# A change to a kernel

A Trainium2 kernel in Tile. Each change is traced through the code before it is run; then its result is given, and at the end why.

## The inputs

From the reference program:

~~~python
D_MODEL = 2048
BATCH = 1
SEQ = 256
DEPTH = 2
N_META = 16
GRID_W = 64
GLA_HEADS = 4
GLA_DK = 128
GLA_DV = 256
GLA_RANK = 16
GLA_TAU = 16.0
GLA_CHUNK = 64
NA_HEADS = 16
NA_DH = 64
NA_WIN_H = 8
NA_WIN_W = 16
NA_QB = 16
NA_KB = 32
D_FF = 4 * D_MODEL
DEEPNORM_ALPHA = (2 * DEPTH) ** 0.25
DEEPNORM_BETA = (8 * DEPTH) ** -0.25
LN_EPS = 1e-5
MIX_WIDTH = GLA_HEADS * GLA_DV + NA_HEADS * NA_DH
PROJ_SIZES = (GLA_HEADS * GLA_DK, GLA_HEADS * GLA_DK, GLA_HEADS * GLA_DV, GLA_HEADS * GLA_DV,
              2 * GLA_RANK, NA_HEADS * NA_DH, NA_HEADS * NA_DH, NA_HEADS * NA_DH)
kernel_name = "hybrid_gla_natten_deepnorm_encoder"
_drawn_inputs = setup_inputs
def setup_inputs(seed: int = 0) -> dict:
    key = jax.random.key(seed)
    ks = jax.random.split(key, 14)
    nrm = jax.random.normal
    f32 = jnp.float32
    p_total = sum(PROJ_SIZES)
    return {
        "x": nrm(ks[0], (BATCH, SEQ, D_MODEL), f32),
        "meta": nrm(ks[1], (N_META, D_MODEL), f32),
        "w_in": nrm(ks[2], (DEPTH, D_MODEL, p_total), f32) * D_MODEL ** -0.5,
        "gla_w_up": nrm(ks[3], (DEPTH, 2, GLA_RANK, GLA_HEADS * GLA_DK), f32) * GLA_RANK ** -0.5,
        "gla_b_up": 0.1 * nrm(ks[4], (DEPTH, 2, GLA_HEADS * GLA_DK), f32),
        "gla_norm_w": 1.0 + 0.02 * nrm(ks[5], (DEPTH, GLA_DV), f32),
        "na_rel_bias": 0.1 * nrm(ks[6], (DEPTH, NA_HEADS, 2 * NA_WIN_H - 1, 2 * NA_WIN_W - 1), f32),
        "w_out": nrm(ks[7], (DEPTH, MIX_WIDTH, D_MODEL), f32) * (MIX_WIDTH ** -0.5 * DEEPNORM_BETA),
        "ln1_w": 1.0 + 0.02 * nrm(ks[8], (DEPTH, D_MODEL), f32),
        "ln1_b": 0.02 * nrm(ks[9], (DEPTH, D_MODEL), f32),
        "w_ff1": nrm(ks[10], (DEPTH, D_MODEL, D_FF), f32) * D_MODEL ** -0.5,
        "w_ff2": nrm(ks[11], (DEPTH, D_FF, D_MODEL), f32) * (D_FF ** -0.5 * DEEPNORM_BETA),
        "ln2_w": 1.0 + 0.02 * nrm(ks[12], (DEPTH, D_MODEL), f32),
        "ln2_b": 0.02 * nrm(ks[13], (DEPTH, D_MODEL), f32),
    }
def setup_inputs(seed=0):
    import zlib
    import numpy as np
    out = dict(_drawn_inputs(seed))
    spreads = {}
    factors = {'gla_b_up': 6.293, 'gla_norm_w': 8.0, 'na_rel_bias': 8.0}
    for name, (base, spread) in spreads.items():
        noise = np.random.default_rng([zlib.crc32(name.encode()), seed]).standard_normal(out[name].shape)
        drawn = base * np.exp(spread * noise) if base else spread * noise
        out[name] = __import__('jax').numpy.asarray(drawn.astype(out[name].dtype))
    for name, factor in factors.items():
        out[name] = (out[name] * factor).astype(out[name].dtype)
    return out
~~~

## The kernel

This version passes the check below.

~~~python
from collections import deque
from contextlib import ExitStack
import concourse.bass as bass
import concourse.tile as tile
from concourse import mybir
F32 = mybir.dt.float32
F32R = mybir.dt.float32r
U8 = mybir.dt.uint8
AF = mybir.ActivationFunctionType
ALU = mybir.AluOpType
PSUM = bass.MemoryType.PSUM
P = 128
D = 2048
DC = D // P
T = 256
NM = 16
L = T + NM
DEPTH = 2
ROWS, GW = 4, 64
GH, GDK, GDV = 4, 128, 256
NAH, NAD = 16, 64
WIN_H, WIN_W = 8, 16
FFC = 64
WB = 1024
LRK = 98
KORDER = list(range(8, 16)) + list(range(8))
NK2 = 48
NKEY = P + NK2
ALPHA = (2 * DEPTH) ** 0.25
EPS = 1e-5
TAU = 16.0
NEG = -1e30
class Trunk:
    def __init__(self, ctx, tc, ins, out):
        self.ctx, self.tc, self.nc = ctx, tc, tc.nc
        self.i, self.out = ins, out
        self.bg, self.fg, self.credit = deque(), deque(), 0
        self.x = [None] * DC
        pool = lambda name, **k: ctx.enter_context(tc.tile_pool(name=name, **k))
        self.cp = pool("const", bufs=1)
        self.xp = pool("xhl", bufs=1)
        self.yp = pool("yhl", bufs=1)
        self.wp = pool("wst", bufs=3)
        self.pm = pool("pm", bufs=4, space=PSUM)
        self.pb = pool("pb", bufs=4, space=PSUM)
    def bank(self):
        return self.pb.tile([P, 512], F32, name="bg", tag="bg")
    def consts(self):
        nc, c = self.nc, self.cp
        t = lambda n, s, d=F32: c.tile(s, d, name=n, tag=n)
        self.vec = t("vec", [P, DEPTH, 66])
        nc.sync.dma_start(self.vec, self.i["vec"].rearrange("l p v -> p l v"))
        self.ident = t("ident", [P, P])
        nc.sync.dma_start(self.ident, self.i["ident"])
        self.sel = t("sel", [LRK, 2])
        nc.sync.dma_start(self.sel, self.i["sel"])
        self.qmask = t("qmask", [NM, NK2])
        nc.sync.dma_start(self.qmask, self.i["qmask"])
        self.mask = t("mask", [P, 7, P], U8)
        raw = self.wp.tile([P, WB], F32, name="raw", tag="raw")[:, :7 * P].rearrange("p (l c) -> p l c", l=7)
        nc.sync.dma_start(raw, self.i["mask"])
        nc.gpsimd.tensor_copy(self.mask, raw)
        self.ones = {}
        for n in (GDV, 4 * P, D):
            self.ones[n] = t(f"ones{n}", [P, P])
            nc.gpsimd.memset(self.ones[n], 1.0 / n)
        self.eps = t("eps", [P, 1])
        nc.gpsimd.memset(self.eps, EPS)
        self.one = t("one", [P, 1])
        nc.gpsimd.memset(self.one, 1.0)
    @staticmethod
    def step(q, n):
        while n > 0 and q:
            try:
                next(q[0])
                n -= 1
            except StopIteration:
                q.popleft()
    def pump(self, fg, bg):
        self.step(self.fg, fg)
        self.credit += bg
        while self.credit >= 1:
            self.step(self.bg, 1)
            self.credit -= 1
    def drain(self):
        while self.bg or self.fg:
            self.step(self.bg, 1)
            self.step(self.fg, 1)
    def weights(self, ap, parts=1):
        nc = self.nc
        size = ap.shape[-1]
        raw, wh, wl = (self.wp.tile([P, WB], d, name=nm, tag=nm)[:, :size]
                       for nm, d in (("raw", F32), ("wh", F32R), ("wl", F32R)))
        for p in range(parts):
            c = slice(p * size // parts, (p + 1) * size // parts)
            nc.sync.dma_start(raw[:, c], ap[:, c])
            nc.scalar.copy(wh[:, c], raw[:, c])
            nc.vector.tensor_tensor(wl[:, c], raw[:, c], wh[:, c].bitcast(F32), ALU.subtract)
        return wh, wl
    def three(self, o, wh, wl, c, xh, xl, n, first, last):
        mm = self.nc.tensor.matmul
        mm(o, lhsT=wh[:, c:c + P], rhs=xh[:, :n], start=first, stop=False)
        mm(o, lhsT=wh[:, c:c + P], rhs=xl[:, :n], start=False, stop=False)
        mm(o, lhsT=wl[:, c:c + P], rhs=xh[:, :n], start=False, stop=last)
    def by_k(self, w, acts, n, evict, before=None):
        ps = [self.pm.tile([P, 512], F32, name="mm", tag="mm") for _ in range(4)]
        nk = len(acts)
        for k in range(nk):
            if k % 2 == 0:
                if before:
                    before(k)
                with self.behind(before == self.apply and k == 0):
                    wh, wl = self.weights(w[k // 2], 2 if before == self.load_x and k < 4 else 1)
            for p, (a, b) in enumerate(((wh, 0), (wl, 0), (wh, 1))):
                for m in range(4):
                    c = (k % 2) * 512 + m * P
                    self.nc.tensor.matmul(ps[m][:, :n], lhsT=a[:, c:c + P], rhs=acts[k][b][:, :n],
                                          start=k + p == 0, stop=k == nk - 1 and p == 2)
        for m in range(4):
            evict(m, ps[m][:, :n])
    def behind(self, on):
        s = ExitStack()
        if on:
            for ins in self.norm["steps"]:
                s.enter_context(self.tc.issue_after(ins))
        return s
    def by_m(self, w, acts, ns, evict, pump=(0, 0)):
        nk = len(acts)
        per = nk // 8
        for m, n in enumerate(ns):
            ps = self.pm.tile([P, 512], F32, name="mm", tag="mm")
            for k in range(nk):
                if k % 8 == 0:
                    wh, wl = self.weights(w[m * per + k // 8])
                self.three(ps[:, :n], wh, wl, (k % 8) * P, *acts[k], n, k == 0, k == nk - 1)
                if k % 8 == 7 and k < nk - 1:
                    self.pump(*pump)
            evict(m, ps[:, :n])
            self.pump(*pump)
    def split(self, src, hi, lo):
        self.nc.scalar.copy(hi, src)
        self.nc.vector.tensor_tensor(lo, src, hi.bitcast(F32), ALU.subtract)
    def pair(self, pool, name, c):
        return tuple(pool.tile([P, L], F32R, name=f"{name}{s}{c}", tag=f"{name}{s}{c}") for s in "hl")
    def layer(self, l):
        nc, tc = self.nc, self.tc
        self.l = l
        self.full = l + 1 < DEPTH
        self.n = n = L if self.full else T
        win = self.i["win"][l]
        with ExitStack() as actx:
            pool = lambda name, **k: actx.enter_context(tc.tile_pool(name=name, **k))
            a = pool("att", bufs=1)
            t = lambda nm, s: a.tile(s, F32, name=nm, tag=nm)
            self.qk = [t(f"qk{h}", [P, 2, L]) for h in range(GH)]
            self.be = [t(f"be{h}", [P, 2, L]) for h in range(GH)]
            self.on = [t(f"on{c}", [P, L]) for c in range(8)]
            self.vt = a
            self.V = [t(f"V{i}", [P if i < 2 else NM, GH * GDV]) for i in range(3)]
            self.y = [None] * DC
            with tc.tile_pool(name="early", bufs=1) as self.ep:
                before = self.load_x if l == 0 else self.apply
                self.by_k(win[0], self.x, n, self.ev_q, before=before)
                self.gate_weights()
                if l == 0:
                    self.consts()
                self.fg.append(self.gates())
                self.by_m(win[1], self.x, [L] * 4, self.ev_k, pump=(1, 0))
                self.by_m(win[2], self.x, [L] * 4, lambda m, ps: self.ev_v(m, ps), pump=(1, 0))
                self.drain()
            self.a2 = pool("att2", bufs=2)
            for h in range(GH):
                self.bg.append(self.gla_head(h))
            self.by_m(win[3], self.x, [L] * 4, lambda m, ps: self.ev_v(4 + m, ps), pump=(1, 0.9))
            for g in range(6):
                ns = [n if (4 * g + m) % 3 == 0 else L for m in range(4)]
                self.by_m(win[4 + g], self.x, ns, lambda m, ps: self.ev_na(4 * g + m, ps), pump=(1, 0.9))
            for g in range(2):
                self.by_m(win[10 + g], self.x, [n] * 4, lambda m, ps: self.ev_r(4 * g + m, ps), pump=(2, 2))
            self.drain()
        self.tail([self.y[c] for c in KORDER])
    def load_x(self, k):
        nc = self.nc
        raw = self.ep.tile([P, 2, L], F32, name="xraw", tag="xraw", bufs=3)
        nc.sync.dma_start(raw, self.i["xT"][:, k:k + 2, :])
        for c in range(2):
            self.x[k + c] = h, lo = self.pair(self.xp, "x", k + c)
            self.split(raw[:, c, :], h, lo)
    def gate_weights(self):
        nc, l, e = self.nc, self.l, self.ep
        self.wraw = e.tile([LRK, 2, GH * GDK], F32, name="wraw", tag="wraw")
        self.traw = e.tile([P, 2, 3, L], F32, name="traw", tag="traw")
        nc.sync.dma_start(self.wraw, self.i["wup"][l])
        nc.sync.dma_start(self.traw, self.i["tri"])
    def gates(self):
        nc, e = self.nc, self.ep
        wh, wl = self.weights(self.i["wlr"][self.l])
        tri = e.tile([P, 2, 3, L], F32R, name="tri", tag="tri")
        nc.scalar.copy(tri, self.traw)
        yield
        uh = e.tile([LRK, 2, GH * GDK], F32R, name="uph", tag="uph")
        up = e.tile([LRK, 2, GH * GDK], F32R, name="up", tag="up")
        nc.scalar.copy(uh, self.wraw)
        nc.vector.tensor_scalar(self.wraw, self.wraw, self.sel[:, 0:1], None, ALU.mult)
        nc.vector.scalar_tensor_tensor(up, uh.bitcast(F32), self.sel[:, 1:2], self.wraw, ALU.mult, ALU.add)
        ps = self.bank()
        o = ps[:32, :L]
        for k in range(DC):
            xh, xl = self.x[k]
            nc.tensor.matmul(o, lhsT=wh[:, k * 32:k * 32 + 32], rhs=xh, start=k == 0, stop=False)
            nc.tensor.matmul(o, lhsT=wh[:, k * 32:k * 32 + 32], rhs=xl, start=False, stop=False)
            nc.tensor.matmul(o, lhsT=wl[:, k * 32:k * 32 + 32], rhs=xh, start=False, stop=k == DC - 1)
        lr = e.tile([LRK, L], F32R, name="lr", tag="lr")
        nc.gpsimd.memset(lr[96:LRK, :].bitcast(F32), 1.0)
        nc.scalar.copy(lr[0:32, :], o)
        nc.scalar.copy(lr[64:96, :], o)
        nc.vector.tensor_tensor(lr[32:64, :], o, lr[0:32, :].bitcast(F32), ALU.subtract)
        yield
        g = {}
        for d in range(2):
            for i in range(3):
                n = P if i < 2 else NM
                z = self.bank()[:n, :]
                nc.tensor.matmul(z, lhsT=lr[:, i * P:i * P + n], rhs=up[:, d, :], start=True, stop=True)
                t = e.tile([P, 512], F32, name="gt", tag="gt", bufs=2)[:n]
                g[d, i] = tuple(e.tile([P, 512], F32R, name=f"g{s}{d}{i}", tag=f"g{s}{d}{i}")[:n] for s in "hl")
                nc.scalar.activation(t, z, AF.Abs)
                nc.scalar.activation(t, t, AF.Exp, scale=-1.0)
                nc.scalar.activation(t, t, AF.Ln, bias=self.one[:n, :])
                nc.vector.scalar_tensor_tensor(t, z, 0.0, t, ALU.min, ALU.subtract)
                self.split(t, *g[d, i])
                yield
        for h in range(GH):
            c = slice(h * GDK, h * GDK + GDK)
            for d in range(2):
                ps = self.bank()[:, :L]
                for i in range(3):
                    n = P if i < 2 else NM
                    for s in range(2):
                        nc.tensor.matmul(ps, lhsT=g[d, i][s][:, c], rhs=tri[:n, d, i, :],
                                         start=i + s == 0, stop=i + s == 3)
                (nc.scalar.copy if d else nc.vector.tensor_copy)(self.be[h][:, d, :], ps)
            yield
    def ev_q(self, m, ps):
        self.nc.scalar.mul(self.qk[m][:, 0, :self.n], ps, GDK ** -0.5)
    def ev_k(self, m, ps):
        self.nc.scalar.copy(self.qk[m][:, 1, :], ps)
    def ev_v(self, c, ps):
        vt = self.vt.tile([P, L], F32, name="gvt", tag="gvt", bufs=2)
        self.nc.scalar.copy(vt, ps)
        self.fg.append(self.v_rows(c, vt))
    def v_rows(self, c, vt):
        nc, pt = self.nc, self.bank()
        for i in range(3):
            n = P if i < 2 else NM
            nc.tensor.transpose(pt[:n, i * P:i * P + P], vt[:, i * P:i * P + n], self.ident)
        for i in range(3):
            n = P if i < 2 else NM
            nc.vector.tensor_copy(self.V[i][:, c * P:c * P + P], pt[:n, i * P:i * P + P])
        yield
    def ev_na(self, j, ps):
        nc, m = self.nc, j % 3
        src = ps[:, :T].rearrange("p (r t w) -> p t r w", t=2, r=ROWS)
        if m == 0:
            t = self.a2.tile([P, L], F32, name="nq", tag="nq")
            nc.scalar.mul(t[:, :T].rearrange("p (t r w) -> p t r w", t=2, r=ROWS), src, NAD ** -0.5)
            if self.full:
                nc.vector.tensor_scalar(t[:, T:], ps[:, T:], NAD ** -0.5, None, ALU.mult)
            self.nqkv = [t]
            return
        t = self.a2.tile([P, 2, NKEY], F32, name=f"n{m}", tag=f"n{m}")
        nc.scalar.copy(t[:, :, :P].rearrange("p t (r w) -> p t r w", r=ROWS), src)
        nc.vector.tensor_copy(t[:, :, P + 32:], ps[:, None, T:L].to_broadcast([P, 2, NM]))
        grid = lambda a: a.rearrange("p (r w) -> p r w", r=ROWS)
        for h, lo in ((0, 0), (1, 24)):
            nc.gpsimd.tensor_copy(grid(t[:, h, P:P + 32]), grid(t[:, 1 - h, :P])[:, :, lo:lo + 8])
        self.nqkv.append(t)
        if m == 2:
            self.fg.append(self.na_pair(j // 3, *self.nqkv))
    def ev_r(self, c, ps):
        nc, n, pool = self.nc, self.n, self.nc.gpsimd
        e, s, p = (self.a2.tile([P, L], F32, name=x, tag=x)[:, :n] for x in ("re", "rs", "rp"))
        nc.scalar.activation(s, ps, AF.Abs)
        nc.scalar.activation(e, s, AF.Exp, scale=-1.0)
        nc.scalar.activation(s, e, AF.Ln, bias=self.one)
        nc.scalar.activation(s, s, AF.Exp, scale=-1.0)
        nc.vector.scalar_tensor_tensor(p, ps, 0.0, e, ALU.min, ALU.mult)
        nc.vector.scalar_tensor_tensor(p, ps, 0.0, p, ALU.max, ALU.add)
        pool.tensor_scalar(e, e, self.one, None, ALU.add)
        pool.tensor_tensor(e, e, s, ALU.mult)
        pool.tensor_scalar(e, e, -1.0, 2.0, ALU.mult, ALU.add)
        pool.tensor_tensor(s, e, s, ALU.mult)
        pool.tensor_tensor(p, p, s, ALU.mult)
        self.ready(c)
        pool.tensor_tensor(p, p, self.on[c][:, :n], ALU.mult)
        self.y[c] = h, lo = self.pair(self.yp, "y", c)
        self.split(p, h[:, :n], lo[:, :n])
    def ready(self, c):
        while self.heads <= c // 2:
            self.step(self.bg, 1)
    def newton(self, y, v, eps, t):
        nc = self.nc
        nc.scalar.activation(y, v, AF.Ln, bias=eps)
        a = nc.scalar.activation(y, y, AF.Exp, scale=-0.5)
        nc.vector.scalar_tensor_tensor(t, v, eps, y, ALU.add, ALU.mult)
        nc.vector.scalar_tensor_tensor(t, t, -0.5, y, ALU.mult, ALU.mult)
        b = nc.vector.scalar_tensor_tensor(y, t, 1.5, y, ALU.add, ALU.mult)
        return a, b
    def gla_head(self, h):
        nc, n, full, a2 = self.nc, self.n, self.full, self.a2
        if h == 0:
            self.heads = 0
        be, qk = self.be[h], self.qk[h]
        bf, eb = be[:, 0, :], be[:, 1, :]
        A = a2.tile([P, 6, P], F32, name="A", tag="A")
        Am = a2.tile([NM, L], F32, name="Am", tag="Am")
        level = lambda: a2.tile([P, 2, L], F32, name="lev", tag="lev", bufs=3)
        q2 = level()[:, 0, :]
        nc.gpsimd.tensor_scalar(q2[:, :n], qk[:, 0, :n], 2.0, None, ALU.mult)
        for lv in (7, 0, 1, 2, 3, 4, 5, 6, 8):
            w = L if full and lv <= 4 else T
            if lv:
                B, hb = 1 << lv, 1 << (lv - 1)
                nb = w // B
                t = level()
                v = lambda a: a[:, :w].rearrange("p (b h) -> p b h", h=B)
                f, e, tq, tk = v(bf), v(eb), v(t[:, 0, :]), v(t[:, 1, :])
                mf = f[:, :, hb - 1:hb].to_broadcast([P, nb, hb])
                me = e[:, :, hb:hb + 1].to_broadcast([P, nb, hb])
                tt = lambda o, x, y: nc.gpsimd.tensor_tensor(o, x, y, ALU.subtract)
                tt(tq[:, :, hb:], f[:, :, hb:], mf)
                tt(tq[:, :, :hb], me, e[:, :, :hb])
                tt(tk[:, :, :hb], mf, f[:, :, :hb])
                tt(tk[:, :, hb:], e[:, :, hb:], me)
                nc.scalar.activation(t[:, :, :w], t[:, :, :w], AF.Exp)
                nc.vector.tensor_tensor(t[:, :, :w], t[:, :, :w], qk[:, :, :w], ALU.mult)
                q, k = t[:, 0, :], t[:, 1, :]
            else:
                q, k = q2, qk[:, 1, :]
            ps = self.bank()
            for s in range(2):
                c, r = (s, s) if lv < 8 else (s, 1 - s)
                nc.tensor.matmul(ps[:, s * P:s * P + P], lhsT=k[:, c * P:c * P + P], rhs=q[:, r * P:r * P + P],
                                 start=True, stop=True)
            if full and lv <= 4:
                nc.tensor.matmul(ps[:NM, T:L], lhsT=k[:, T:L], rhs=q[:, T:L], start=True, stop=True)
            p2 = ps[:, :T].rearrange("p (s c) -> p s c", s=2)
            if lv >= 7:
                nc.scalar.copy(A[:, 1:4:2, :] if lv == 8 else A[:, 0:5:4, :], p2)
            else:
                mk = self.mask[:, lv:lv + 1, :].to_broadcast([P, 2, P])
                nc.vector.copy_predicated(A[:, 0:5:4, :], mk, p2)
            if full and lv == 0:
                nc.vector.tensor_copy(Am[:, T:L], ps[:NM, T:L])
            elif full and lv <= 4:
                nc.vector.copy_predicated(Am[:, T:L], self.mask[:NM, lv, :NM], ps[:NM, T:L])
            yield
        t = level()
        bm, e0 = bf[:, L - 1:L], eb[:, 0:1]
        ts = nc.gpsimd.tensor_scalar
        ts(t[:, 0, :T], bf[:, :T], bm, None, ALU.subtract)
        ts(t[:, 1, T:L], bf[:, T:L], bm, -1.0, ALU.subtract, ALU.mult)
        ts(t[:, 0, T:L], eb[:, T:L], e0, -1.0, ALU.subtract, ALU.mult)
        ts(t[:, 1, :T], eb[:, :T], e0, None, ALU.subtract)
        nc.scalar.activation(t, t, AF.Exp)
        nc.vector.tensor_tensor(t[:, 0, :n], t[:, 0, :n], qk[:, 0, :n], ALU.mult)
        nc.vector.tensor_tensor(t[:, 1, :], t[:, 1, :], qk[:, 1, :], ALU.mult)
        ps = self.bank()
        nc.tensor.matmul(ps[:NM, :T], lhsT=t[:, 1, T:L], rhs=t[:, 0, :T], start=True, stop=True)
        if full:
            for s in range(2):
                nc.tensor.matmul(ps[:, T + s * NM:T + s * NM + NM], lhsT=t[:, 1, s * P:s * P + P],
                                 rhs=t[:, 0, T:L], start=True, stop=True)
            nc.vector.tensor_copy(A[:, 2:6:3, :NM], ps[:, T:T + 2 * NM].rearrange("p (s c) -> p s c", s=2))
        nc.scalar.copy(Am[:, :T], ps[:NM, :T])
        yield
        af = A.rearrange("p s c -> p (s c)")
        os_ = []
        sq = a2.tile([P, 2, L], F32, name="sq", tag="sq", bufs=1)
        for e in range(2):
            o = self.bank()[:, :n]
            c = slice(h * GDV + e * P, h * GDV + e * P + P)
            nc.tensor.matmul(o, lhsT=self.V[0][:, c], rhs=af[:, :n], start=True, stop=False)
            nc.tensor.matmul(o, lhsT=self.V[1][:, c], rhs=af[:, 384:384 + n], start=False, stop=False)
            nc.tensor.matmul(o, lhsT=self.V[2][:, c], rhs=Am[:, :n], start=False, stop=True)
            nc.scalar.activation(sq[:, e, :n], o, AF.Square)
            os_.append(o)
            yield
        nc.gpsimd.tensor_tensor(sq[:, 0, :n], sq[:, 0, :n], sq[:, 1, :n], ALU.add)
        ms = self.bank()[:, :n]
        nc.tensor.matmul(ms, lhsT=self.ones[GDV], rhs=sq[:, 0, :n], start=True, stop=True)
        rs = a2.tile([P, L], F32, name="grs", tag="grs", bufs=1)[:, :n]
        tn = a2.tile([P, L], F32, name="gtn", tag="gtn", bufs=1)[:, :n]
        self.newton(rs, ms, self.eps, tn)
        yield
        for e in range(2):
            nc.vector.scalar_tensor_tensor(self.on[2 * h + e][:, :n], os_[e], self.vec[:, self.l, 64 + e:65 + e], rs,
                                           ALU.mult, ALU.mult)
        self.heads = h + 1
        yield
    def softmax(self, s, st, u):
        nc = self.nc
        nc.vector.tensor_reduce(st[:, 0:u], s, mybir.AxisListType.X, ALU.max, negate=True)
        for t in range(u):
            nc.scalar.activation(s[:, t, :], s[:, t, :], AF.Exp, bias=st[:, t:t + 1], accum_out=st[:, u + t:u + t + 1])
        nc.vector.reciprocal(st[:, 2 * u:3 * u], st[:, u:2 * u])
        r = st[:, 2 * u:3 * u, None].to_broadcast([s.shape[0], u, s.shape[2]])
        nc.gpsimd.tensor_tensor(s, s, r, ALU.mult)
    def na_pair(self, c, q, k, v):
        nc, b = self.nc, self.a2
        heads = [slice(hh * NAD, hh * NAD + NAD) for hh in range(2)]
        two = lambda a: a.rearrange("p (t c) -> p t c", t=2)
        bias = b.tile([P, 4, NKEY], F32, name="nb", tag="nb")
        nc.sync.dma_start(bias, self.i["nab"][self.l, c])
        s = b.tile([P, 4, NKEY], F32, name="ns", tag="ns")
        st = b.tile([P, 12], F32, name="nst", tag="nst")
        ps = [self.bank() for _ in range(2)]
        for t in range(2):
            for hh, hs in enumerate(heads):
                nc.tensor.matmul(ps[hh][:, t * NKEY:t * NKEY + NKEY], lhsT=q[hs, t * P:t * P + P], rhs=k[hs, t, :],
                                 start=True, stop=True)
        for hh in range(2):
            nc.vector.tensor_tensor(s[:, hh:4:2, :], two(ps[hh][:, :2 * NKEY]), bias[:, 2 * hh:2 * hh + 2, :], ALU.add)
        self.softmax(s, st, 4)
        yield
        if self.full:
            sm = b.tile([NM, 2, NK2], F32, name="ms", tag="ms")
            mt = b.tile([NM, 6], F32, name="mst", tag="mst")
            for hh, hs in enumerate(heads):
                ps = self.bank()
                nc.tensor.matmul(ps[:NM, :NK2], lhsT=q[hs, T:L], rhs=k[hs, 0, P:], start=True, stop=True)
                nc.vector.tensor_tensor(sm[:, hh, :], ps[:NM, :NK2], self.qmask, ALU.add)
            self.softmax(sm, mt, 2)
            yield
        pv = self.bank()
        for t in range(2):
            nc.tensor.transpose(pv[:, t * P:t * P + P], v[:, t, :P], self.ident)
            nc.tensor.transpose(pv[:NK2, T + t * P:T + t * P + P], v[:, t, P:], self.ident)
        v1 = b.tile([P, 2, P], F32, name="v1", tag="v1")
        v2 = b.tile([NK2, 2, P], F32, name="v2", tag="v2")
        nc.scalar.copy(v1, two(pv[:, :T]))
        nc.vector.tensor_copy(v2, two(pv[:NK2, T:]))
        yield
        p1 = b.tile([P, 4, P], F32, name="p1", tag="p1", bufs=1)
        p2 = b.tile([NK2, 4, P], F32, name="p2", tag="p2", bufs=1)
        for t in range(2):
            pt = self.bank()
            for hh in range(2):
                u = 2 * t + hh
                nc.tensor.transpose(pt[:, hh * P:hh * P + P], s[:, u, :P], self.ident)
                nc.tensor.transpose(pt[:NK2, T + hh * P:T + hh * P + P], s[:, u, P:], self.ident)
            nc.scalar.copy(p1[:, 2 * t:2 * t + 2, :], two(pt[:, :T]))
            nc.vector.tensor_copy(p2[:, 2 * t:2 * t + 2, :], two(pt[:NK2, T:]))
        yield
        if self.full:
            pt = self.bank()
            for t in range(2):
                nc.tensor.transpose(pt[:NK2, t * NM:t * NM + NM], sm[:, t, :], self.ident[:NM, :NM])
            pm = b.tile([NK2, 2, NM], F32, name="pm", tag="pm")
            nc.vector.tensor_copy(pm, two(pt[:NK2, :2 * NM]))
        po = self.bank()
        for u in range(4):
            t, hs = u // 2, heads[u % 2]
            r = po[hs, t * P:t * P + P]
            nc.tensor.matmul(r, lhsT=v1[:, t, hs], rhs=p1[:, u, :], start=True, stop=False)
            nc.tensor.matmul(r, lhsT=v2[:, t, hs], rhs=p2[:, u, :], start=False, stop=True)
        if self.full:
            for t, hs in enumerate(heads):
                nc.tensor.matmul(po[hs, T:L], lhsT=v2[:, 0, hs], rhs=pm[:, t, :], start=True, stop=True)
        self.y[8 + c] = h, lo = self.pair(self.yp, "y", 8 + c)
        src = po[:, :T].rearrange("p (t r w) -> p t r w", t=2, r=ROWS)
        perm = lambda a: a[:, :T].rearrange("p (r t w) -> p t r w", t=2, r=ROWS)
        self.split(src, perm(h), perm(lo))
        if self.full:
            self.split(po[:, T:L], h[:, T:L], lo[:, T:L])
        yield
    def tail(self, y):
        nc, tc, l, n = self.nc, self.tc, self.l, self.n
        last = l == DEPTH - 1
        with ExitStack() as c:
            pool = lambda name, **k: c.enter_context(tc.tile_pool(name=name, **k))
            self.lp = pool("ln", bufs=1)
            self.l3 = pool("ln3", bufs=3)
            acc = self.acc = self.lp.tile([P, DC, L], F32, name="acc", tag="acc")
            up = pool("u", bufs=1)
            for k in range(DC):
                h, lo = self.x[k]
                nc.gpsimd.tensor_tensor(acc[:, k, :n], h[:, :n].bitcast(F32), lo[:, :n].bitcast(F32), ALU.add)
            for g in range(4):
                f = lambda m, ps: self.ln_part(4 * g + m, 0, ps)
                if g:
                    self.by_m(self.i["wout"][l, g], y, [n] * 4, f, pump=(1, 0))
                else:
                    self.by_k(self.i["wout"][l, 0], y, n, f)
            self.ln_stats(0)
            for half in range(2):
                u = []
                def ev_f(m, ps, g):
                    k = 4 * g + m
                    h, lo = self.pair(self.yp, "y", k) if k < DC else self.pair(up, "u", k)
                    t = self.l3.tile([P, L], F32, name="ft", tag="ft")[:, :n]
                    nc.scalar.activation(t, ps, AF.Relu)
                    nc.vector.tensor_tensor(t, t, t, ALU.mult)
                    self.split(t, h[:, :n], lo[:, :n])
                    u.append((h, lo))
                for g in range(8):
                    f = lambda m, ps: ev_f(m, ps, g)
                    w = self.i["wff1"][l, 8 * half + g]
                    if half or g:
                        self.by_m(w, self.x, [n] * 4, f)
                    else:
                        self.by_k(w, self.x, n, f, before=self.apply)
                def ev_2(m, ps, g):
                    k = 4 * g + m
                    a = acc[:, k, :n]
                    if half == 0:
                        nc.vector.scalar_tensor_tensor(a, a, ALPHA, ps, ALU.mult, ALU.add)
                    else:
                        self.ln_part(k, 1, ps)
                for g in range(4):
                    self.by_m(self.i["wff2"][l, half, g], u, [n] * 4, lambda m, ps: ev_2(m, ps, g),
                              pump=(1, 0))
            self.ln_stats(1)
            if last:
                self.ln_out()
    def ln_part(self, k, which, ps):
        nc, n, acc, tt = self.nc, self.n, self.acc, self.nc.vector.tensor_tensor
        a = acc[:, k, :n]
        if k > 3:
            tt(a, a, ps, ALU.add)
        else:
            nc.vector.scalar_tensor_tensor(a, a, 1.0 if which else ALPHA, ps, ALU.mult, ALU.add)
        if k == 0:
            t = lambda nm: self.lp.tile([P, L], F32, name=nm, tag=nm)[:, :n]
            self.s1, self.s2, self.cs = t("s1"), t("s2"), t("cs")
        if k < 3:
            return
        wide = lambda v, m: v[:, None, :].to_broadcast([P, m, n])
        if k == 3:
            p = self.bank()[:, :n]
            tt(self.s2, acc[:, 0, :n], acc[:, 1, :n], ALU.add)
            nc.gpsimd.tensor_tensor(self.s1, acc[:, 2, :n], a, ALU.add)
            tt(self.s2, self.s2, self.s1, ALU.add)
            nc.tensor.matmul(p, lhsT=self.ones[4 * P], rhs=self.s2, start=True, stop=True)
            nc.scalar.copy(self.cs, p)
            tt(acc[:, :4, :n], acc[:, :4, :n], wide(self.cs, 4), ALU.subtract)
        for j in range(4) if k == 3 else [k]:
            d = acc[:, j, :n]
            sq = self.s2 if j == 0 else self.l3.tile([P, L], F32, name="sqv", tag="sqv")[:, :n]
            nc.scalar.activation(sq, d, AF.Square)
            if j == DC - 1:
                self.last = d, sq
            elif j == 1:
                nc.gpsimd.tensor_tensor(self.s1, acc[:, 0, :n], d, ALU.add)
            elif j > 1:
                nc.gpsimd.tensor_tensor(self.s1, self.s1, d, ALU.add)
            if 0 < j < DC - 1:
                tt(self.s2, self.s2, sq, ALU.add)
        if k == DC - 2:
            self.fg.append(self.ln_sums())
        if k < DC - 1:
            b = acc[:, k + 1, :n]
            if which:
                nc.gpsimd.tensor_tensor(b, b, self.cs, ALU.subtract)
            else:
                nc.vector.scalar_tensor_tensor(b, b, ALPHA, self.cs, ALU.mult, ALU.subtract)
    def ln_sums(self):
        n, one = self.n, self.ones[D]
        self.p12 = [self.bank()[:, :n] for _ in range(2)]
        for p, s in zip(self.p12, (self.s1, self.s2)):
            self.nc.tensor.matmul(p, lhsT=one, rhs=s, start=True, stop=False)
        yield
    def ln_stats(self, which):
        nc, n, lp = self.nc, self.n, self.lp
        t = lambda nm: lp.tile([P, L], F32, name=nm, tag=nm)[:, :n]
        p1, p2 = self.p12
        for p, s in zip(self.p12, self.last):
            nc.tensor.matmul(p, lhsT=self.ones[D], rhs=s, start=False, stop=True)
        var, rs, tn, mu = t("var"), t("rs"), t("tn"), t("mu")
        nc.scalar.activation(tn, p1, AF.Square)
        nc.scalar.copy(mu, p1)
        v = nc.vector.tensor_tensor(var, p2, tn, ALU.subtract)
        self.norm = dict(mu=mu, rs=rs, base=32 * which, layer=self.l, n=n, acc=self.acc, centred=0, scaled=0)
        self.ln_wide(2, 0, nc.vector)
        a, b = self.newton(rs, var, self.eps, tn)
        self.norm["steps"] = [x.ins for x in (a, v)]
    def ln_wide(self, upto, op, eng):
        f = self.norm
        key, by, alu = ("centred", f["mu"], ALU.subtract) if op == 0 else ("scaled", f["rs"], ALU.mult)
        a, m = f[key], upto - f[key]
        if m > 0:
            v = f["acc"][:, a:upto, :f["n"]]
            eng.tensor_tensor(v, v, by[:, None, :].to_broadcast([P, m, f["n"]]), alu)
            f[key] = upto
    def ln_chunk(self, k):
        f = self.norm
        v = lambda o: self.vec[:, f["layer"], f["base"] + o + k:f["base"] + o + k + 1]
        return f["acc"][:, k, :f["n"]], (v(0), v(DC))
    def apply(self, k):
        nc, n = self.nc, self.norm["n"]
        if k == 0:
            self.ln_wide(1, 1, nc.vector)
            self.ln_wide(2, 1, nc.vector)
        for c in (k, k + 1):
            a, how = self.ln_chunk(c)
            self.x[c] = h, lo = self.pair(self.xp, "x", c)
            nc.scalar.activation(h[:, :n], a, AF.Identity, bias=how[1], scale=how[0])
            nc.gpsimd.tensor_scalar(a, a, how[0], how[1], ALU.mult, ALU.add)
            nc.vector.tensor_tensor(lo[:, :n], a, h[:, :n].bitcast(F32), ALU.subtract)
        if k < DC - 2:
            self.ln_wide(k + 4, 0, nc.vector)
            self.ln_wide(k + 4, 1, nc.vector)
    def ln_out(self):
        nc = self.nc
        for k in range(0, DC, 2):
            self.ln_wide(k + 2, 0, nc.vector)
        for k in range(0, DC, 2):
            self.ln_wide(k + 2, 1, nc.gpsimd if k % 8 == 6 else nc.vector)
            for c in (k, k + 1):
                a, (w, b) = self.ln_chunk(c)
                if c % 4 == 1:
                    (nc.gpsimd if c % 8 == 1 else nc.vector).tensor_scalar(a, a, w, b, ALU.mult, ALU.add)
                else:
                    nc.scalar.activation(a, a, AF.Identity, bias=b, scale=w)
            nc.sync.dma_start(self.out[:, k:k + 2, :], self.norm["acc"][:, k:k + 2, :self.n])
def layout(inputs):
    import numpy as np
    a = {k: np.asarray(v) for k, v in inputs.items()}
    f = np.float32
    x = np.concatenate([a["x"][0], a["meta"]], axis=0)
    o = {"xT": x.reshape(L, DC, P).transpose(2, 1, 0)}
    w = a["w_in"]
    q, k, v, r = w[:, :, 0:512], w[:, :, 512:1024], w[:, :, 1024:2048], w[:, :, 2048:3072]
    lr, nq, nk, nv = w[:, :, 3072:3104], w[:, :, 3104:4128], w[:, :, 4128:5152], w[:, :, 5152:6176]
    c = lambda m, j: m[:, :, j * P:j * P + P]
    cols = [q, k, v] + [c(m, j) for j in range(8) for m in (nq, nk, nv)] + [r]
    def tiles(m, kinds, halves=1):
        d, kk, n = m.shape
        nk = kk // P // halves
        m = m.reshape(d, halves, nk, P, n // 512, 512).transpose(0, 1, 4, 2, 3, 5)
        out = np.empty((d, halves, n // 512, nk // 2, P, WB), f)
        for g in range(n // 512):
            s = m[:, :, g]
            if g in kinds:
                s = s.reshape(d, halves, nk // 2, 2, P, 512).transpose(0, 1, 2, 4, 3, 5)
            else:
                s = s.reshape(d, halves, nk // 8, 8, P, 4, P).transpose(0, 1, 5, 2, 4, 3, 6)
            out[:, :, g] = s.reshape(d, halves, nk // 2, P, WB)
        return out if halves > 1 else out[:, 0]
    o["win"] = tiles(np.concatenate(cols, axis=2), (0,))
    o["wlr"] = lr.reshape(DEPTH, DC, P, 32).transpose(0, 2, 1, 3).reshape(DEPTH, P, 512)
    o["wout"] = tiles(a["w_out"].reshape(DEPTH, DC, P, D)[:, KORDER].reshape(DEPTH, D, D), (0,))
    o["wff1"] = tiles(a["w_ff1"], (0,))
    o["wff2"] = tiles(a["w_ff2"], (), 2)
    wup = np.zeros((DEPTH, LRK, 2, GH * GDK), f)
    for s in range(0, 96, 32):
        wup[:, s:s + 16, 0], wup[:, s + 16:s + 32, 1] = a["gla_w_up"][:, 0], a["gla_w_up"][:, 1]
    wup[:, 96] = wup[:, 97] = a["gla_b_up"]
    o["wup"] = wup
    low = np.zeros(LRK, bool)
    low[64:96] = low[97] = True
    o["sel"] = np.stack([low, 1 - 2 * low], axis=1).astype(f)
    per = lambda m: m.reshape(DEPTH, DC, P).transpose(0, 2, 1)
    o["vec"] = np.concatenate([per(a["ln1_w"]), per(a["ln1_b"]), per(a["ln2_w"]), per(a["ln2_b"]),
                               a["gla_norm_w"].reshape(DEPTH, 2, P).transpose(0, 2, 1)], axis=2)
    p = np.arange(P)
    rb = a["na_rel_bias"]
    nab = np.zeros((DEPTH, NAH, 2, P, NKEY), f)
    qr, qc = p // 32, p % 32
    for t in range(2):
        kr = np.concatenate([p // 32, np.arange(32) // 8])
        kc = np.concatenate([t * 32 + p % 32, (32, 24)[t] + np.arange(32) % 8])
        cc = t * 32 + qc
        cs = np.clip(cc - WIN_W // 2, 0, GW - WIN_W)
        inside = (kc[None] >= cs[:, None]) & (kc[None] < cs[:, None] + WIN_W)
        dr = kr[None] - qr[:, None] + WIN_H - 1
        dc = np.clip(kc[None] - cc[:, None], -(WIN_W - 1), WIN_W - 1) + WIN_W - 1
        nab[:, :, t, :, :160] = np.where(inside, rb[:, :, dr, dc], f(NEG))
    o["nab"] = nab.reshape(DEPTH, 8, 4, P, NKEY).transpose(0, 1, 3, 2, 4)
    seq = np.concatenate([NM + np.arange(T), np.arange(NM)])
    tri = np.zeros((2, 3 * P, L), f)
    tri[0, :L] = (seq[:, None] <= seq[None]) / TAU
    tri[1, :L] = (seq[:, None] < seq[None]) / TAU
    o["tri"] = tri.reshape(2, 3, P, L).transpose(2, 0, 1, 3)
    xor = p[:, None] ^ p[None]
    lev = np.where(xor == 0, 0, np.floor(np.log2(np.maximum(xor, 1))) + 1)
    o["mask"] = np.stack([lev == i for i in range(7)], axis=1).astype(f)
    o["ident"] = np.eye(P, dtype=f)
    qm = np.zeros((NM, NK2), f)
    qm[:, :32] = NEG
    o["qmask"] = qm
    return {k: np.ascontiguousarray(v) for k, v in o.items()}
def program(nc, arrays):
    ins = {n: nc.dram_tensor(f"in_{n}", a.shape, mybir.dt.from_np(a.dtype), kind="ExternalInput").ap()
           for n, a in arrays.items()}
    out = nc.dram_tensor("out_0", (P, DC, T), F32, kind="ExternalOutput").ap()
    with tile.TileContext(nc) as tc, ExitStack() as ctx:
        nc.scalar.preload_act_table_set("natural_log_exp_and_others")
        k = Trunk(ctx, tc, ins, out)
        for l in range(DEPTH):
            k.layer(l)
def kernel(**inputs):
    import numpy as np
    import concourse.bacc as bacc
    from concourse.bass_utils import run_bass_kernel_spmd as run
    arrays = layout(inputs)
    nc = bacc.Bacc("TRN2", target_bir_lowering=False, num_devices=1)
    program(nc, arrays)
    r = run(nc, [{f"in_{n}": a for n, a in arrays.items()}], core_ids=[0])
    got = r.results[0]["out_0"]
    return np.ascontiguousarray(got.transpose(2, 1, 0).reshape(1, T, D))
~~~

## The check

Each version is built for the chip and then run in the instruction-level simulator with its race detector on. The run must end, and the outputs must be finite and agree with the reference within bounds. A version can fail by a data race, a semaphore race, a deadlock, NaN or inf, wrong values, a read of memory that it has not written, or a refusal by the build. The simulator fills memory that was never written with NaN and refuses most reads of bytes that still belong to an earlier tile. Tile gives a tile its slot at its first write; tiles of one tag take their slots in the order in which the code first writes them, while other ready work may be reordered; a deadlock over slots is found when the kernel is built.

## Change 1, to the kernel above

~~~diff
--- before.py
+++ after.py
@@ -102,28 +102,20 @@
         mm(o, lhsT=wh[:, c:c + P], rhs=xh[:, :n], start=first, stop=False)
         mm(o, lhsT=wh[:, c:c + P], rhs=xl[:, :n], start=False, stop=False)
         mm(o, lhsT=wl[:, c:c + P], rhs=xh[:, :n], start=False, stop=last)
-    def by_k(self, w, acts, n, evict, before=None):
+    def by_k(self, w, acts, n, before=lambda k: None, fine=0, late=0):
         ps = [self.pm.tile([P, 512], F32, name="mm", tag="mm") for _ in range(4)]
         nk = len(acts)
         for k in range(nk):
             if k % 2 == 0:
-                if before:
-                    before(k)
-                with self.behind(before == self.apply and k == 0):
-                    wh, wl = self.weights(w[k // 2], 2 if before == self.load_x and k < 4 else 1)
+                before(k)
+                with self.tc.issue_after(self.norm["start"]) if k < late else ExitStack():
+                    wh, wl = self.weights(w[k // 2], 2 if k < fine else 1)
             for p, (a, b) in enumerate(((wh, 0), (wl, 0), (wh, 1))):
                 for m in range(4):
                     c = (k % 2) * 512 + m * P
                     self.nc.tensor.matmul(ps[m][:, :n], lhsT=a[:, c:c + P], rhs=acts[k][b][:, :n],
                                           start=k + p == 0, stop=k == nk - 1 and p == 2)
-        for m in range(4):
-            evict(m, ps[m][:, :n])
-    def behind(self, on):
-        s = ExitStack()
-        if on:
-            for ins in self.norm["steps"]:
-                s.enter_context(self.tc.issue_after(ins))
-        return s
+        return [p[:, :n] for p in ps]
     def by_m(self, w, acts, ns, evict, pump=(0, 0)):
         nk = len(acts)
         per = nk // 8
@@ -159,8 +151,12 @@
             self.V = [t(f"V{i}", [P if i < 2 else NM, GH * GDV]) for i in range(3)]
             self.y = [None] * DC
             with tc.tile_pool(name="early", bufs=1) as self.ep:
-                before = self.load_x if l == 0 else self.apply
-                self.by_k(win[0], self.x, n, self.ev_q, before=before)
+                if l:
+                    ps = self.by_k(win[0], self.x, n, self.apply, late=6)
+                else:
+                    ps = self.by_k(win[0], self.x, n, self.load_x, fine=4)
+                for m in range(4):
+                    self.ev_q(m, ps[m])
                 self.gate_weights()
                 if l == 0:
                     self.consts()
@@ -176,9 +172,11 @@
                 ns = [n if (4 * g + m) % 3 == 0 else L for m in range(4)]
                 self.by_m(win[4 + g], self.x, ns, lambda m, ps: self.ev_na(4 * g + m, ps), pump=(1, 0.9))
             for g in range(2):
-                self.by_m(win[10 + g], self.x, [n] * 4, lambda m, ps: self.ev_r(4 * g + m, ps), pump=(2, 2))
+                self.by_m(win[10 + g], self.x, [n] * 4, lambda m, ps: self.ev_r(4 * g + m, ps), pump=(1, 2))
+            y = [self.y[c] for c in KORDER]
+            ps = self.by_k(self.i["wout"][l, 0], y, n, lambda k: self.pump(1, 2))
             self.drain()
-        self.tail([self.y[c] for c in KORDER])
+        self.tail(y, ps)
     def load_x(self, k):
         nc = self.nc
         raw = self.ep.tile([P, 2, L], F32, name="xraw", tag="xraw", bufs=3)
@@ -291,21 +289,26 @@
         pool.tensor_scalar(e, e, -1.0, 2.0, ALU.mult, ALU.add)
         pool.tensor_tensor(s, e, s, ALU.mult)
         pool.tensor_tensor(p, p, s, ALU.mult)
+        self.y[c] = self.pair(self.yp, "y", c)
+        self.fg.append(self.gated(c, p))
+    def gated(self, c, p):
+        n, (h, lo) = self.n, self.y[c]
+        yield
         self.ready(c)
-        pool.tensor_tensor(p, p, self.on[c][:, :n], ALU.mult)
-        self.y[c] = h, lo = self.pair(self.yp, "y", c)
+        self.nc.gpsimd.tensor_tensor(p, p, self.on[c][:, :n], ALU.mult)
+        yield
         self.split(p, h[:, :n], lo[:, :n])
+        yield
     def ready(self, c):
         while self.heads <= c // 2:
             self.step(self.bg, 1)
     def newton(self, y, v, eps, t):
         nc = self.nc
         nc.scalar.activation(y, v, AF.Ln, bias=eps)
-        a = nc.scalar.activation(y, y, AF.Exp, scale=-0.5)
+        nc.scalar.activation(y, y, AF.Exp, scale=-0.5)
         nc.vector.scalar_tensor_tensor(t, v, eps, y, ALU.add, ALU.mult)
         nc.vector.scalar_tensor_tensor(t, t, -0.5, y, ALU.mult, ALU.mult)
-        b = nc.vector.scalar_tensor_tensor(y, t, 1.5, y, ALU.add, ALU.mult)
-        return a, b
+        nc.vector.scalar_tensor_tensor(y, t, 1.5, y, ALU.add, ALU.mult)
     def gla_head(self, h):
         nc, n, full, a2 = self.nc, self.n, self.full, self.a2
         if h == 0:
@@ -474,7 +477,7 @@
         if self.full:
             self.split(po[:, T:L], h[:, T:L], lo[:, T:L])
         yield
-    def tail(self, y):
+    def tail(self, y, ps):
         nc, tc, l, n = self.nc, self.tc, self.l, self.n
         last = l == DEPTH - 1
         with ExitStack() as c:
@@ -484,14 +487,15 @@
             acc = self.acc = self.lp.tile([P, DC, L], F32, name="acc", tag="acc")
             up = pool("u", bufs=1)
             for k in range(DC):
-                h, lo = self.x[k]
-                nc.gpsimd.tensor_tensor(acc[:, k, :n], h[:, :n].bitcast(F32), lo[:, :n].bitcast(F32), ALU.add)
-            for g in range(4):
-                f = lambda m, ps: self.ln_part(4 * g + m, 0, ps)
-                if g:
-                    self.by_m(self.i["wout"][l, g], y, [n] * 4, f, pump=(1, 0))
+                h, lo = (t[:, :n].bitcast(F32) for t in self.x[k])
+                if k < 4:
+                    nc.vector.tensor_tensor(acc[:, k, :n], h, lo, ALU.add)
+                    self.ln_part(k, 0, ps[k])
                 else:
-                    self.by_k(self.i["wout"][l, 0], y, n, f)
+                    nc.gpsimd.tensor_tensor(acc[:, k, :n], h, lo, ALU.add)
+            self.shift(4, 0)
+            for g in range(1, 4):
+                self.by_m(self.i["wout"][l, g], y, [n] * 4, lambda m, ps: self.ln_part(4 * g + m, 0, ps), pump=(1, 0))
             self.ln_stats(0)
             for half in range(2):
                 u = []
@@ -509,7 +513,8 @@
                     if half or g:
                         self.by_m(w, self.x, [n] * 4, f)
                     else:
-                        self.by_k(w, self.x, n, f, before=self.apply)
+                        for m, ps in enumerate(self.by_k(w, self.x, n, self.apply, late=6)):
+                            f(m, ps)
                 def ev_2(m, ps, g):
                     k = 4 * g + m
                     a = acc[:, k, :n]
@@ -558,12 +563,14 @@
                 tt(self.s2, self.s2, sq, ALU.add)
         if k == DC - 2:
             self.fg.append(self.ln_sums())
-        if k < DC - 1:
-            b = acc[:, k + 1, :n]
-            if which:
-                nc.gpsimd.tensor_tensor(b, b, self.cs, ALU.subtract)
-            else:
-                nc.vector.scalar_tensor_tensor(b, b, ALPHA, self.cs, ALU.mult, ALU.subtract)
+        if k < DC - 1 and (which or k > 3):
+            self.shift(k + 1, which)
+    def shift(self, k, which):
+        b = self.acc[:, k, :self.n]
+        if which:
+            self.nc.gpsimd.tensor_tensor(b, b, self.cs, ALU.subtract)
+        else:
+            self.nc.vector.scalar_tensor_tensor(b, b, ALPHA, self.cs, ALU.mult, ALU.subtract)
     def ln_sums(self):
         n, one = self.n, self.ones[D]
         self.p12 = [self.bank()[:, :n] for _ in range(2)]
@@ -579,19 +586,18 @@
         var, rs, tn, mu = t("var"), t("rs"), t("tn"), t("mu")
         nc.scalar.activation(tn, p1, AF.Square)
         nc.scalar.copy(mu, p1)
-        v = nc.vector.tensor_tensor(var, p2, tn, ALU.subtract)
+        nc.vector.tensor_tensor(var, p2, tn, ALU.subtract)
         self.norm = dict(mu=mu, rs=rs, base=32 * which, layer=self.l, n=n, acc=self.acc, centred=0, scaled=0)
         self.ln_wide(2, 0, nc.vector)
-        a, b = self.newton(rs, var, self.eps, tn)
-        self.norm["steps"] = [x.ins for x in (a, v)]
+        self.newton(rs, var, self.eps, tn)
     def ln_wide(self, upto, op, eng):
         f = self.norm
         key, by, alu = ("centred", f["mu"], ALU.subtract) if op == 0 else ("scaled", f["rs"], ALU.mult)
         a, m = f[key], upto - f[key]
         if m > 0:
             v = f["acc"][:, a:upto, :f["n"]]
-            eng.tensor_tensor(v, v, by[:, None, :].to_broadcast([P, m, f["n"]]), alu)
             f[key] = upto
+            return eng.tensor_tensor(v, v, by[:, None, :].to_broadcast([P, m, f["n"]]), alu)
     def ln_chunk(self, k):
         f = self.norm
         v = lambda o: self.vec[:, f["layer"], f["base"] + o + k:f["base"] + o + k + 1]
@@ -600,7 +606,7 @@
         nc, n = self.nc, self.norm["n"]
         if k == 0:
             self.ln_wide(1, 1, nc.vector)
-            self.ln_wide(2, 1, nc.vector)
+            self.norm["start"] = self.ln_wide(2, 1, nc.vector).ins
         for c in (k, k + 1):
             a, how = self.ln_chunk(c)
             self.x[c] = h, lo = self.pair(self.xp, "x", c)
@@ -608,7 +614,8 @@
             nc.gpsimd.tensor_scalar(a, a, how[0], how[1], ALU.mult, ALU.add)
             nc.vector.tensor_tensor(lo[:, :n], a, h[:, :n].bitcast(F32), ALU.subtract)
         if k < DC - 2:
-            self.ln_wide(k + 4, 0, nc.vector)
+            with self.tc.issue_after(self.norm["start"]):
+                self.ln_wide(k + 4, 0, nc.vector)
             self.ln_wide(k + 4, 1, nc.vector)
     def ln_out(self):
         nc = self.nc
~~~

### Trace

1. The hunks in order.
 - `by_k` loses `evict` and `behind`, takes `before`, `fine`, `late`, and returns four views of the "mm" banks.
 - `layer`: win[0] evicts through `ev_q` after the call. The two `ev_r` groups pump `(1, 2)` in place of `(2, 2)`. The wout group 0 `by_k` moves before `self.drain()`, with `lambda k: self.pump(1, 2)` as `before`.
 - `ev_r` creates the y pair, but the multiply by `on` and the split move to the generator `gated`, queued on `fg`.
 - `newton` returns nothing; the `steps` list goes.
 - `tail` takes `ps`, adds x into acc for k < 4 on VectorE, runs `ln_part` for chunks 0 to 3, then `self.shift(4, 0)`.
 - wff1 group 0 evicts in a loop after `by_k`.
 - `ln_part` calls `shift`, skipping k = 3 when `which` is 0.
 - `ln_wide` returns its instruction; `apply` stores `start` and puts the later centring behind it.

2. win[0]. Layer 0 calls `by_k(..., self.load_x, fine=4)` with `late=0`. `self.norm["start"] ... if k < late` is evaluated only when the condition is true, so no missing `norm` is touched. Layer 1 calls `before(0)` = `apply(0)` first, which sets `self.norm["start"] = self.ln_wide(2, 1, nc.vector).ins`. There `scaled` is 1 after `ln_wide(1, 1, ...)`, so m = 1 and an instruction is returned, not None. Each norm is a fresh dict with `scaled=0`, so this holds at every `apply(0)`. The first use of `start` comes after it is set.

3. `issue_after(start)` adds edges only on start's engine. The `wl` subtracts and the `ln_wide(k + 4, 0, ...)` are traced on VectorE after `start` and feed nothing that `start` needs, since `start` reads acc chunk 1 and `rs`. No cycle is seen there.

4. The tail. For k = 0 to 3, `nc.vector.tensor_tensor(acc[:, k, :n], h, lo, ALU.add)` precedes `self.ln_part(k, 0, ps[k])`. At k = 3 the group sum needs chunks 0 to 3 only, all written. The shift of chunk 4 would precede its x sum if left in `ln_part`; `and (which or k > 3)` skips it, and `self.shift(4, 0)` stands after the loop that writes acc[4] on GpSimd. For `which` = 1 the shift of chunk 4 at k = 3 still happens. The four "mm" banks held from `by_k` are read here before the next `by_m` writes a tile of that tag, and `drain` uses only "bg" banks. This place is consistent.

5. Who writes the y tiles that the moved `by_k` reads? `y = [self.y[c] for c in KORDER]` gives acts[0..7] = y[8..15] and acts[8..15] = y[0..7]. The pairs y[0..7] exist as objects from `self.y[c] = self.pair(self.yp, "y", c)`, but their only writer is now `self.split(p, h[:, :n], lo[:, :n])` in `gated`, emitted when `fg` is stepped. Whether every split is emitted before the matmul that reads it depends on the number of steps, so they must be counted.

6. The rate. In `by_m` with nk = 16, `if k % 8 == 7 and k < nk - 1` fires at k = 7 only, and one pump follows `evict`. That is two pumps per m, eight per group. With `pump=(1, 2)` each gives one `fg` step. In `step`, a StopIteration pops the queue without lowering `n`, so finished generators cost nothing.

7. State of `fg` on entry to win[10], layer 0. `na_pair` has five yields when full: softmax, meta softmax, v rows, p rows, final. Pair c is queued at j = 3c + 2, and six pumps separate two such evictions, so pair 6 is finished before pair 7 is queued. Pair 7 is queued at j = 23, the last eviction of win[9], and only one pump follows. It has had one step; four remain.

8. Trips through win[10], one step per pump, with `gated(c)` needing three steps (empty first part, multiply, split).
 - m = 0: pair 7 step 2; `ev_r(0)` queues gated 0; pair 7 step 3.
 - m = 1: pair 7 step 4; gated 1 queued; pair 7 step 5, which sets y[15].
 - m = 2: gated 0 step 1; gated 2 queued; gated 0 step 2.
 - m = 3: gated 0 step 3; gated 3 queued; gated 1 step 1.

9. win[11], eight steps: gated 1 steps 2 and 3, gated 2 steps 1 to 3, gated 3 steps 1 to 3. Gated 4 to 7 remain, twelve steps. y[15] is set, so building the list `y` raises no None.

10. The `by_k` on wout. `before(k)` runs on even k, one `fg` step each: k = 0, 2, 4 take gated 4 steps 1 to 3; k = 6, 8, 10 take gated 5 steps 1 to 3; k = 12 takes gated 6 step 1; k = 14 takes gated 6 step 2, the GpSimd multiply. The middle reads hold: at k = 8, y[0] is long written, at k = 12, y[4] was split at k = 4, and at k = 13, y[5] was split at k = 10.

11. The last trips do not hold. At k = 14, `rhs=acts[k][b][:, :n]` is y[6], whose split would be gated 6 step 3. At k = 15 it is y[7], whose generator has not begun. Both splits are emitted only by `self.drain()` after `by_k` returns.

12. Can another path step `fg` in time? `ready` steps only `self.bg`, `gla_head` steps no queue, and the second argument of `pump` goes to `bg`. Total check: 4 steps for pair 7 plus 24 for eight gated generators make 28; available are 16 + 8 = 24. The shortfall of four is gated 6 step 3 and gated 7 steps 1 to 3. Two steps per pump in the `ev_r` groups would have given 40.

13. What the matmuls then read. In layer 0, yh6, yl6, yh7 and yl7 have had no earlier tile in the "yhl" pool, because the other writers of those tags, `ev_f` and layer 1, come later. Traced reads before any write have no producer to wait for; the later split becomes a write after a read. The tile has not received a slot, or its bytes were never written. A deadlock report for a slot given only at the later write is conceivable, but the printed lines do not show the builder's handling. Layer 1 has four yields per pair and falls short by three, the same kind of fault.

14. The remaining place: "rp" has two buffers, and `p` now lives until its split. `ev_r(7)` writes a tile that needs gated 5's split, emitted later, at k = 10. That split hangs on GpSimd, ScalarE and head 2 work and not on the wout matmuls, so reordered ready work can release it. The bg count supports this: about 50 of 56 head steps are done before win[10], and `ready` completes any missing head. No certain cycle is found here.

15. Weighing. The unwritten reads at k = 14 and 15 follow from trace order on every schedule; the "rp" wait is only possible. The forecast is a read of memory never written, met first in layer 0's wout group 0, with NaN as its consequence and a slot complaint as the less likely face.

Verdict before the run: it reads memory that it has not written, or goes out of bounds (chance of passing: 4 in 100).

### Result

The version read memory that it had not written, or went out of bounds.

~~~text
RuntimeError: Attempt to read data for sbuf tensor yh6_4786 (id: 606) accessed memory that's uninitialized
~~~

## Trying a fix

Steps 11 and 12 found this fault. The message's `yh6_4786` is the high tile of y[6], read at k = 14 of the moved wout `by_k`, ahead of the split in `gated`. The repair must supply four missing `fg` steps in layer 0 and three in layer 1 before those reads.

~~~diff
--- before.py
+++ after.py
@@ -175,5 +175,5 @@
                 self.by_m(win[10 + g], self.x, [n] * 4, lambda m, ps: self.ev_r(4 * g + m, ps), pump=(1, 2))
             y = [self.y[c] for c in KORDER]
-            ps = self.by_k(self.i["wout"][l, 0], y, n, lambda k: self.pump(1, 2))
+            ps = self.by_k(self.i["wout"][l, 0], y, n, lambda k: self.pump(2, 2))
             self.drain()
         self.tail(y, ps)
~~~

Layer 0 enters `by_k` with twelve steps left, layer 1 with eleven; two per even k emit both final splits by k = 10. In layer 0 y[4] to y[7] are split at k = 2, 4, 8 and 10, before reads at 12 to 15. No tile is added. The "rp" wait remains, but its releasing splits are traced sooner. A wrong value that the first error hid, or a cycle new with the changed trace order, is the residual risk. Chance of passing: 88 in 100.

The patched version passed the check.

The run confirms that two `fg` steps per even k put every y split ahead of its read, in both layers, and that the "rp" wait did not stop the build; the patched version was not run on a chip. The patch cures the fault. It gives up the slower stepping inside the wout `by_k`. The order still rests on a count that no line of the kernel checks: another yield could break it. Pumping `(2, 2)` in the two `ev_r` groups is another place to mend.

## Why change 1 failed

The deciding rule comes from the code's emission order: dependencies follow traced accesses, so a read traced before any write has no producer to wait for, and the later write waits for the read instead. The refused read bears this out.

The kernel before the change was protected because `ev_r` split inline and the wout `by_k` ran in `tail`, after `self.drain()`.

A chip would be harmed (not run): its matmuls would use bytes that the split had not produced, and would give wrong sums.

The trace in hindsight. The forecast was right. Steps 10 to 12 decided it, and they hold.

The message settles step 13's doubt about a deadlock report: the build went through and the read itself was refused. Step 14's "rp" wait is settled as far as the build and the simulator go: the patched version keeps those two buffers and passed. Step 13's shortfall in layer 1 recounts to 27 steps due against 24. It was not met by the failing run, which stopped in layer 0, and the patched version removes it with the same line. Step 13's handling of a late first write rested on unprinted builder code.

To carry over. When a write moves into a generator that is stepped by pumps, count the steps available before the first reader is emitted, or see that the code steps the generator past that write before it emits the reader, as `ready` does for the heads and `drain` does for both queues.
